# A change to a kernel

A Trainium2 kernel in Tile. Each change is traced through the code before it is run; then its result is given, and at the end why.

## The inputs

From the reference program:

~~~python
D_MODEL = 1024
BATCH = 1
SEQ = 1024
DEPTH = 1
DEC_BATCH = 8
DEC_SEQ = 8
PAST_LEN = 256
PAGE_SIZE = 128
GDN_HEADS = 4
GDN_DK = 128
GDN_DV = 128
GDN_QKV = GDN_HEADS * (2 * GDN_DK + GDN_DV)
CONV_W = 4
GDN_CHUNK = 64
NSA_HEADS = 8
NSA_KV_HEADS = 2
NSA_HD = 64
NSA_REP = NSA_HEADS // NSA_KV_HEADS
CMP_LEN = 32
CMP_STRIDE = 16
SEL_BLOCK = 64
N_SEL = 16
WINDOW = 512
Q_BLOCK = 128
SAMPLE_Q_BLOCK = 1
NSA_KV_W = 2 * NSA_KV_HEADS * NSA_HD
MIX_W = GDN_HEADS * GDN_DV + NSA_HEADS * NSA_HD
D_FF = (8 * D_MODEL + 3 * 256 - 1) // (3 * 256) * 256
IN_SIZES = (GDN_QKV, GDN_HEADS, GDN_HEADS, GDN_HEADS * GDN_DV,
            NSA_HEADS * NSA_HD, NSA_KV_W, NSA_KV_W, NSA_KV_W, 3 * NSA_HEADS)
IN_SPLITS = tuple(int(s) for s in np.cumsum(IN_SIZES)[:-1])
N_IN = sum(IN_SIZES)
NEG_INF = -1e30
FORCE_BONUS = 1e4
EPS = 1e-6
kernel_name = "hybrid_gdn_nsa_decode_step"
~~~

The reference program's inputs, by name, type and shape:

~~~text
x_prompt: float32 [1, 1024, 1024]
x_sample: float32 [8, 8, 1024]
cache_cmp_kv: float32 [1, 20, 128, 2, 2, 64]
cache_slc_kv: float32 [1, 20, 128, 2, 2, 64]
page_table: int32 [8, 2]
cache_win_kv: float32 [1, 8, 256, 2, 2, 64]
state_gdn: float32 [1, 8, 4, 128, 128]
state_conv: float32 [1, 8, 3, 1536]
norm_mix: float32 [1, 1024]
w_in: float32 [1, 1024, 3360]
conv_w: float32 [1, 4, 1536]
gdn_a_log: float32 [1, 4]
gdn_dt_bias: float32 [1, 4]
gdn_norm: float32 [1, 128]
nsa_cmp_w: float32 [1, 32, 2, 64, 64]
nsa_cmp_pe: float32 [1, 32, 2, 64]
nsa_norm: float32 [1, 64]
w_out: float32 [1, 1024, 1024]
norm_ffn: float32 [1, 1024]
w_ffn_in: float32 [1, 1024, 5632]
w_ffn_out: float32 [1, 2816, 1024]
norm_final: float32 [1024]
~~~

## The kernel

This version passes the check below. Parts that the changes do not touch are left out, as marked.

~~~python
from contextlib import ExitStack
import concourse.bass as bass
import concourse.tile as tile
from concourse import mybir
from concourse._compat import with_exitstack
from concourse.masks import make_identity
F32 = mybir.dt.float32
F32R = mybir.dt.float32r
I32 = mybir.dt.int32
BF16 = mybir.dt.bfloat16
AF = mybir.ActivationFunctionType
OP = mybir.AluOpType
PSUM = bass.MemoryType.PSUM
DRAM = bass.MemoryType.DRAM
D = 1024
T = 1024
NSEQ, TS = 8, 8
NS = NSEQ * TS
N_IN = 3360
D_FF = 2816
NFF = D_FF // 128
EPS = 1e-6
NEG = -1e30
# ... lines 24 to 29 stand in the diff
def bc(ap, shape):
    return ap.to_broadcast(shape)
class Piece:
    def __init__(self, name, t0, nt, samples):
        self.name, self.t0, self.nt, self.samples = name, t0, nt, samples
        self.np = nt * 128
        self.n = self.np + (NS if samples else 0)
        k = -(-self.n // 512)
        self.sub = self.n // k
        self.subs = [(i * self.sub, self.sub) for i in range(k)]
        self.tiles = [(t, i * 128, 128) for i, t in enumerate(range(t0, t0 + nt))]
        if samples:
            self.tiles.append((8, self.np, NS))
# ... lines 43 to 49 stand in the diff
    def run(self, us):
        self.left += us
        while self.left > 0 and self.gens:
            self._step()
        self.left = min(self.left, 0.0)
    def drain(self, gen=None):
        while self.gens and (gen is None or gen in self.gens):
            self._step()
    def _step(self):
        self.on = True
        try:
            self.left -= next(self.gens[0])
        except StopIteration:
            self.gens.pop(0)
        self.on = False
@with_exitstack
def hybrid_step(ctx, tc, I, O, NA=4, dbg=None, upto=99, F=()):
    nc = tc.nc
    A = Piece("a", 0, NA, False)
    B = Piece("b", NA, 8 - NA, True)
    def dram(name, shape):
        if dbg is not None and name in dbg:
# ... lines 72 to 74 left out
    consts = ctx.enter_context(tc.tile_pool(name="consts", bufs=1))
    wpool = ctx.enter_context(tc.tile_pool(name="wpool", bufs=1))
    small = ctx.enter_context(tc.tile_pool(name="small", bufs=1))
# ... lines 78 to 80 left out
    main = []
    def note(ins):
        if not fl.on:
            main.append(ins.ins)
    def mm(*a, **k):
        if fl.on and LOW:
# ... lines 87 to 92 left out
    fl = Filler(tc, main)
    FS = dict(F)
    def fill(us, kind="x"):
        fl.run(us * FS.get(kind, 1.0))
# ... lines 97 to 110 left out
    def rsqrt(out, ss, scale, eps, n, tag="rs"):
        t = small.tile([128, 16], F32, name="rs_t", tag=tag, bufs=1 if tag == "rsd" else 4)
        p = ss.shape[0]
        nc.vector.tensor_scalar(t[0:p, 0:n], ss, scale, eps, op0=OP.mult, op1=OP.add)
        nc.gpsimd.tensor_tensor(out, t[0:p, 0:n], mhalf[0:p, 0:n], op=OP.pow)
    def load_w(parts, nk, n, name):
# ... lines 117 to 120 left out
        nc.scalar.activation(hi, raw, AF.Copy)
# ... lines 122 to 124 left out
    def split(hi, lo, src):
        nc.scalar.activation(hi, src, AF.Copy)
# ... lines 127 to 144 left out
    def x_rows(t, c0=0, c1=D):
        if t < 8:
            return I["x_prompt"][0, t * 128:(t + 1) * 128, c0:c1]
        return I["x_sample"].rearrange("s t c -> (s t) c")[:, c0:c1]
    def sumsq(src, ss, m, width):
        scr = small.tile([128, width], F32, name="sq", tag=f"sq{width}", bufs=1)
        nc.scalar.activation(scr[0:m], src, AF.Square, accum_out=ss)
    def norm_T(xt, m, gb, hi, lo, c0, out, dump, ps=pd, st=None, ss=None):
        if ss is None:
            ss = small.tile([128, 1], F32, name="n_ss", tag="n_ss", bufs=2)
            nc.scalar.activation(dump[0:m], xt[0:m], AF.Square, accum_out=ss[0:m])
        r = small.tile([128, 1], F32, name="n_r", tag="n_r", bufs=2)
        rsqrt(r[0:m], ss[0:m], 1.0 / D, EPS, 1, "rsd")
        nc.vector.scalar_tensor_tensor(out[0:m], xt[0:m], r[0:m], gb[0:m], op0=OP.mult, op1=OP.mult)
        for q in range(2):
            if ps is pf:
                fill(1.2, "h")
            pt = ps(name="pt")
            for k in range(4):
                tp(pt[:, k * m:k * m + m], out[0:m, (4 * q + k) * 128:(4 * q + k + 1) * 128],
                                    ident[0:m, 0:m])
            v = pt[:, 0:4 * m].rearrange("p (k m) -> p k m", k=4)
            split(hi[:, 4 * q:4 * q + 4, c0:c0 + m], lo[:, 4 * q:4 * q + 4, c0:c0 + m], v)
        if st is not None and m == NS:
            beside(st, hi[:, :, c0:c0 + m], lo[:, :, c0:c0 + m])
# ... lines 170 to 173 left out
    def make_hT(P, pool, xpool, dpool, tag, bufs):
        hi = pool.tile([128, 8, P.n], F32R, name="hT", tag="hT", bufs=1)
        lo = pool.tile([128, 8, P.n], F32R, name="lT", tag="lT", bufs=1)
        st = pool.tile([128, 8, 2 * NS], F32R, name="sT", tag="sT", bufs=1) if P.samples else None
        for t, c0, m in P.tiles:
            xt = xpool.tile([128, D], F32, name="xt", tag=tag, bufs=bufs)
            nc.sync.dma_start(xt[0:m], x_rows(t))
            if not gb0:
                gb0.append(bcast_row(I["norm_mix"], "gb", small, "gb"))
            dump = dpool.tile([128, D], BF16, name="dump", tag="dump", bufs=1)
            norm_T(xt, m, gb0[0], hi, lo, c0, xt, dump, pf if P is B else pd, st)
        return hi, lo, st
    def right(name):
        return tc.alloc_tile_pool(name=name, bufs=1, side="right", reuse_waits="tile")
    hb, ha, hs = right("hb"), right("ha"), right("hs")
    gb0 = []
    x0 = tc.alloc_tile_pool(name="x0", bufs=1, reuse_waits="tile")
    hT = make_hT(A, ha, x0, x0, "x0", XB)
# ... lines 192 to 199 left out
    nc.gpsimd.affine_select(ramp, ramp, pattern=[[-1, 1024]], compare_op=OP.is_ge, fill=NEG,
# ... lines 201 to 203 left out
    nc.gpsimd.affine_select(wramp, wramp, pattern=[[1, 640]], compare_op=OP.is_gt, fill=NEG,
# ... lines 205 to 207 left out
    nc.vector.tensor_scalar(cramp, cramp, 15.5, None, op0=OP.add)
    nc.gpsimd.affine_select(cramp, cramp, pattern=[[-16, 120]], compare_op=OP.is_ge, fill=NEG,
# ... lines 210 to 221 left out
    nc.gpsimd.affine_select(neg, neg, pattern=[[-1, 128]], compare_op=OP.is_ge, fill=NEG,
# ... lines 223 to 225 left out
    nc.gpsimd.affine_select(negT, negT, pattern=[[1, 128]], compare_op=OP.is_ge, fill=NEG,
# ... lines 227 to 235 left out
    nc.gpsimd.affine_select(neg_s.rearrange("p (s t) -> p s t", t=TS),
                            neg[0:NS, 0:NS].rearrange("p (s t) -> p s t", t=TS),
                            pattern=[[TS, NSEQ], [0, TS]], compare_op=OP.is_ge, fill=NEG,
                            base=TS - 1, channel_multiplier=-1)
    neg_sT = consts.tile([NS, NS], F32, name="neg_sT")
    nc.gpsimd.affine_select(neg_sT.rearrange("p (s t) -> p s t", t=TS),
                            negT[0:NS, 0:NS].rearrange("p (s t) -> p s t", t=TS),
                            pattern=[[-TS, NSEQ], [0, TS]], compare_op=OP.is_ge, fill=NEG,
# ... lines 244 to 263 left out
    for i in range(2):
        cw_row = small.tile([4, 768], F32, name="cw_row", tag="xn", bufs=2)
# ... lines 266 to 289 left out
    kvm = tc.alloc_tile_pool(name="kvm", bufs=1)
# ... lines 291 to 299 left out
    gg, dcs, eds, egs, bes = (kvm.tile([128, 9, 4], F32, name=n) for n in ("gg", "dcs", "eds", "egs", "bes"))
# ... lines 301 to 309 left out
    def kv_rows(br, t, n=1):
# ... lines 311 to 315 left out
    def in_proj(P, hT, pool, pool1):
        hi, lo, st_ = hT
        w_in = I["w_in"][0]
        def feature(c0, evac):
            w = [load_w([(w_in[512 * k:512 * k + 512, c0:c0 + 128], 0)], 4, 128, "wi") for k in range(2)]
            for s0, ns in P.subs:
                acc = pd()
                for k in range(8):
                    wh, wl = w[k // 4]
                    mm3(acc[:, 0:ns], wh[:, k % 4], wl[:, k % 4], hi[:, k, s0:s0 + ns], lo[:, k, s0:s0 + ns],
                        k == 0, k == 7)
                    if k == 7:
                        evac(s0, ns, acc)
                    yield pe_us(3 * ns)
        def token(parts, n, evac):
            w = [load_w([(w_in[256 * k:256 * k + 256, c0:c0 + m], c) for c0, m, c in parts], 2, n, "wt")
                 for k in range(4)]
            for t, c0, m in P.tiles:
                acc = pd()
                for k in range(8):
# ... lines 336 to 338 left out
                    else:
                        rows(acc, n, hi[:, k, c0:c0 + m], lo[:, k, c0:c0 + m], wh[:, k % 2], wl[:, k % 2],
                             k == 0, k == 7)
                    if k == 7:
                        if m == NS:
                            s = pool.tile([NS, 288], F32, name="srow", tag="srow", bufs=1)
                            nc.scalar.activation(s[:, 0:n], acc[NS:2 * NS, 0:n], AF.Copy)
                            nc.vector.tensor_tensor(s[:, 0:n], acc[0:NS, 0:n], s[:, 0:n], op=OP.add)
                            acc = s
                        evac(t, c0, m, acc)
                    yield pe_us((2 if m == NS else 3) * n)
        def evac_small(t, c0, m, acc):
            kv_evac("w", t, m, acc)
            nc.scalar.activation(sm[0:m, t], acc[0:m, 256:288], AF.Copy)
        def kv_evac(br, t, m, acc):
            if t == 8:
                st = Vn[br]
                nc.scalar.activation(st, acc[0:m, 0:256], AF.Copy)
# ... lines 357 to 367 left out
            nc.scalar.activation(st, acc[:, 0:256], AF.Copy)
            nc.sync.dma_start(kv_rows(br, t).rearrange("t c g d -> t (c g d)"), st)
        def part1():
            yield from token([(C_WIN, 256, 0), (C_NG, 24, 256), (C_BA, 8, 280)], 288, evac_small)
            nx = 3 + P.np + (11 * NSEQ if P.samples else 0)
            ny = nx - 3
            for f in range(12):
# ... lines 375 to 379 left out
                def evac(s0, ns, acc, xp=xp, xs=xs):
                    npr = min(ns, P.np - s0)
                    nc.scalar.activation(xp[:, 3 + s0:3 + s0 + npr], acc[:, 0:npr], AF.Copy)
                    if npr < ns:
                        nc.scalar.activation(xs[:, :, 3:11], acc[:, npr:ns].rearrange("p (s t) -> p s t", t=TS),
                                             AF.Copy)
                yield from feature(C_QKV + 128 * f, evac)
# ... lines 387 to 392 left out
                nc.scalar.activation(y, xp[:, 0:ny], AF.Copy, scale=cw[:, f, 0:1])
                for j in range(1, 4):
                    nc.vector.scalar_tensor_tensor(y, xp[:, j:j + ny], cw[:, f, j:j + 1], y, op0=OP.mult, op1=OP.add)
                th = xp[:, 0:ny]
                nc.scalar.activation(th, y, AF.Tanh)
                nc.vector.scalar_tensor_tensor(y, th, 1.0, y, op0=OP.add, op1=OP.mult)
# ... lines 399 to 404 left out
            for q in range(2):
                def evac(t, c0, m, acc, q=q):
                    th = pool1.tile([128, 256], F32, name="gth", tag="gth", bufs=2)
                    nc.scalar.activation(th[0:m], acc[0:m, 0:256], AF.Tanh, scale=0.5)
                    nc.vector.tensor_scalar(th[0:m], th[0:m], 0.5, 0.5, op0=OP.mult, op1=OP.add)
                    nc.vector.tensor_tensor(th[0:m], acc[0:m, 0:256], th[0:m], op=OP.mult)
                    nc.sync.dma_start(gs_d[row0(t):row0(t) + m, 256 * q:256 * q + 256], th[0:m])
                yield from token([(C_GATE + 256 * q, 256, 0)], 256, evac)
        def part2():
            yield from token([(C_SLC, 256, 0)], 256, lambda t, c0, m, acc: kv_evac("s", t, m, acc))
            def cmp_evac(t, c0, m, acc):
                st = pool.tile([128, 256], F32, name="kvst", tag="kvst", bufs=2)
                nc.scalar.activation(st[0:m], acc[0:m, 0:256], AF.Copy)
# ... lines 418 to 420 left out
            yield from token([(C_CMP, 256, 0)], 256, cmp_evac)
            for f in range(4):
                qt = pool.tile([128, P.n], F32, name="qt", tag="y", bufs=2)
                def evac(s0, ns, acc, qt=qt, f=f):
                    nc.scalar.activation(qt[:, s0:s0 + ns], acc[:, 0:ns], AF.Copy, scale=qsc[:, f:f + 1])
                yield from feature(C_NQ + 128 * f, evac)
# ... lines 427 to 429 left out
    def cmp_T(st, dst, sub0):
        fill(0.4, "c")
        pt = pm(name="pct")
        for c in range(2):
            tp(pt[:, 128 * c:128 * c + 128], st[:, 128 * c:128 * c + 128], ident)
        for c in range(2):
            for g in range(2):
                v = pt[64 * g:64 * g + 64, 128 * c:128 * c + 128].rearrange("p (s l e) -> p s l e", s=8, l=8)
                for e in range(2):
                    o = dst[64 * e:64 * e + 64, c, :, g, sub0:sub0 + 8].rearrange("p l s -> p s l")
                    if (g + e) % 2 == 0:
                        nc.scalar.activation(o, v[:, :, :, e], AF.Copy)
                    else:
                        nc.vector.tensor_copy(o, v[:, :, :, e])
    def token_scalars(P):
# ... lines 445 to 451 left out
        nc.vector.tensor_scalar(e, e, 1.0, None, op0=OP.add)
# ... lines 453 to 455 left out
        nc.vector.tensor_scalar(b, b, 1.0, None, op0=OP.add)
        nc.vector.reciprocal(beta[:, t0:t1], b)
        z = tmp(4, "sz")
        nc.vector.tensor_tensor(z, sm[:, t0:t1, 28:32], bc(dtb[:, None, :], [128, n, 4]), op=OP.add)
# ... lines 460 to 464 left out
        nc.vector.tensor_tensor(z, z, u, op=OP.add)
        nc.vector.tensor_tensor(gg[:, t0:t1], z, bc(nega[:, None, :], [128, n, 4]), op=OP.mult)
        for a, b, m, U, same in ((t0, min(t1, 8), 128, umr, bc(ones, [128, 128])), (8, t1, NS, um_sr, same_s)):
            if a < b:
                w = 4 * (b - a)
                p = pm(name="pdc")
                g = gg[0:m, a:b].rearrange("p t h -> p (t h)")
# ... lines 472 to 501 left out
    def u4(pool, name, bufs=1, p=128, n=512, tag=None):
# ... lines 503 to 506 left out
    def gdn_G(gp, t, m):
        NG, NGT = (neg, negT) if m == 128 else (neg_s, neg_sT)
        sc = []
        for i in (1, 0, 2):
            x = gp.tile([128, 4, 128], F32, name="sc", tag="sc" if i else "B", bufs=2 if i else 1)
            nc.sync.dma_start(x[:, :, 0:m], sT_d[4 * i:4 * i + 4, :, row0(t):row0(t) + m].rearrange("f p t -> p f t"))
            sc.append(x)
# ... lines 514 to 522 left out
        pwT = u4(gp, "pwT", tag="A")
        nc.vector.tensor_tensor(h4(pwT, m, m), bc(NGT[0:m, None, 0:m], [m, 4, m]), h4(pw, m, m), op=OP.subtract)
        nc.scalar.activation(pwT[0:m, 0:4 * m], pwT[0:m, 0:4 * m], AF.Exp)
        nc.vector.tensor_tensor(h4(pw, m, m), h4(pw, m, m), bc(NG[0:m, None, 0:m], [m, 4, m]), op=OP.add)
        nc.scalar.activation(pw[0:m, 0:4 * m], pw[0:m, 0:4 * m], AF.Exp)
        kr, qT, vr = sc
        ss = small.tile([128, 8], F32, name="ss", tag="ss8", bufs=2)
        kn, vb = u4(gp, "kn", 2), u4(gp, "vb", 2)
        for i, (x, dst) in enumerate(((kr, kn), (qT, None), (vr, vb))):
# ... lines 532 to 535 left out
            if i < 2:
                for h in range(4):
                    sumsq(p[0:m, 128 * h:128 * h + 128], ss[0:m, 4 * i + h:4 * i + h + 1], m, 128)
            if dst is not None:
                nc.scalar.activation(dst[0:m], p[0:m], AF.Copy)
        r = small.tile([128, 8], F32, name="r8", tag="r8", bufs=2)
        rsqrt(r[0:m], ss[0:m], 1.0, EPS, 8)
        br = small.tile([128, 8], F32, name="br", tag="br", bufs=2)
# ... lines 544 to 560 left out
        be = small.tile([128, 4], F32, name="be", tag="be", bufs=4)
# ... lines 562 to 569 left out
    def gdn_blocks(gp, R):
# ... lines 571 to 592 left out
        for k, src in enumerate((x, xT)):
# ... lines 594 to 599 left out
    def gdn_inverse(gp, R, xz):
# ... lines 601 to 656 left out
        nc.scalar.activation(zv[0:64, :, 64:128], p4[0:64, 0:256].rearrange("p (h d) -> p h d", h=4),
                             AF.Copy, scale=-1.0)
        return Z
    def gdn_out(gp, t, m, po, rq):
        gs = u4(gp, "gs", tag="gs")
        nc.sync.dma_start(gs[0:m], gs_d[row0(t):row0(t) + m])
        ss = small.tile([128, 4], F32, name="oss", tag="oss", bufs=2)
        for h in range(4):
            sumsq(po[0:m, 128 * h:128 * h + 128], ss[0:m, h:h + 1], m, 128)
        nc.vector.tensor_tensor(ss[0:m], ss[0:m], rq[0:m, 4:8], op=OP.mult)
        r = small.tile([128, 4], F32, name="orr", tag="orr", bufs=2)
        rsqrt(r[0:m], ss[0:m], 1.0 / 128, EPS, 4)
        nc.vector.tensor_tensor(r[0:m], r[0:m], rq[0:m, 0:4], op=OP.mult)
        on = u4(gp, "on", tag="nw")
        nc.vector.tensor_tensor(on[0:m], po[0:m], gs[0:m], op=OP.mult)
        nc.vector.tensor_tensor(h4(on, m), h4(on, m), bc(r[0:m, :, None], [m, 4, 128]), op=OP.mult)
        nc.gpsimd.dma_start(mix_d[row0(t):row0(t) + m, 0:512], on[0:m])
    def gdn_chunk(gp, t, R, xz):
# ... lines 675 to 687 left out
        nc.scalar.activation(nw, pw, AF.Copy, scale=-1.0)
# ... lines 689 to 695 left out
        nc.scalar.activation(vn, pu, AF.Copy)
# ... lines 697 to 708 left out
        nc.vector.tensor_tensor(S1, h4(sg, 128), h4(pS, 128), op=OP.add)
        gdn_out(gp, t, 128, po, R["rq"])
    def gdn_sample(gp, R, xz):
# ... lines 712 to 727 left out
        wq = gp.tile([128, 4, NSEQ, 2, TS], F32, name="wq", tag="A", bufs=1)
        nc.scalar.activation(wq[:, :, :, 0], pw[:, 0:4 * m].rearrange("p (h s t) -> p h s t", h=4, t=TS), AF.Copy)
# ... lines 730 to 751 left out
        vn = u4(gp, "vn", tag="A")
        nc.scalar.activation(vn[0:m], pz[0][0:m], AF.Copy)
        nc.vector.tensor_tensor(vn[0:m], pu[0:m], vn[0:m], op=OP.subtract)
        oq = u4(gp, "oq", tag="nw")
        nc.scalar.activation(oq[0:m], pz[1][0:m], AF.Copy)
# ... lines 757 to 762 left out
        nc.vector.tensor_tensor(ot[0:m], po[0:m], oq[0:m], op=OP.add)
        gdn_out(gp, 8, m, ot, R["rq"])
        for s in range(NSEQ):
# ... lines 766 to 774 left out
            nc.vector.tensor_tensor(Ss, Ss, h4(p, 128), op=OP.add)
# ... lines 776 to 778 left out
    def gdn(name, tiles):
        nonlocal gz, Zf_s
        gp = tc.alloc_tile_pool(name="gp" + name, bufs=1, reuse_waits="tile")
# ... lines 782 to 791 left out
        before = None
        for t, c0, m in tiles:
# ... lines 794 to 815 left out
    def compress_prompt(pool, n0, n):
        cwt = load_cmpw(pool, "cmpw")
        s0 = n0 // 8 * 8
        cmpT = pool.tile([128, 2, 8, 2, n0 + n + 1 - s0], F32, name="cmpT", tag="cmpT", bufs=1)
        for t in range(s0 // 8, (n0 + n + 1) // 8):
            st = pool.tile([128, 256], F32, name="cst", tag="cst", bufs=2)
            nc.sync.dma_start(st, kv_rows("c", t).rearrange("t c g d -> t (c g d)"))
            cmp_T(st, cmpT, 8 * t - s0)
        def evac(c, p):
            if c == 0:
                nc.scalar.activation(Kc[0:64, :, n0:n0 + n], p, AF.Identity, bias=pec[:, 0:1])
                t = pool.tile([64, 2, n], F32, name="ckt", tag="ckt", bufs=1)
                nc.vector.tensor_scalar(t, p, pec[:, 0:1], None, op0=OP.add)
                nc.vector.tensor_tensor(Kc[64:128, :, n0:n0 + n], t, Kc[0:64, :, n0:n0 + n], op=OP.subtract)
            else:
                nc.vector.tensor_scalar(cvT[:, :, n0:n0 + n], p, pec[:, 1:2], None, op0=OP.add)
        compress(cwt, cmpT, n0 - s0, n, evac)
# ... lines 833 to 839 left out
    def page_index():
        pt = consts.tile([128, 16], I32, name="pt")
        nc.sync.dma_start(pt, bass.AP(tensor=I["page_table"].tensor, offset=0, ap=[[0, 128], [1, 16]]))
        ptf = consts.tile([128, 16], F32, name="ptf")
        nc.vector.tensor_copy(ptf, pt)
# ... lines 845 to 847 left out
        nc.vector.scalar_tensor_tensor(idx, ptf, 128.0, row, op0=OP.mult, op1=OP.add)
# ... lines 849 to 853 left out
    def compress_sample(pool):
# ... lines 855 to 859 left out
        for c in range(2):
# ... lines 861 to 863 left out
            for e in range(2):
                for hh in range(2):
                    for g in range(2):
                        nc.vector.tensor_copy(sT[64 * e:64 * e + 64, c, :, g, 128 + hh], v[64 * e:64 * e + 64, hh, :, e])
# ... lines 868 to 872 left out
        def evac(c, p):
            nc.vector.tensor_copy(pec[:, c:c + 1], p[:, 0, 128:129])
            nc.vector.tensor_scalar(ct[c], p, pec[:, c:c + 1], None, op0=OP.add)
# ... lines 876 to 883 left out
    def pieces(nt, front):
        k = -(-(front + 128 * nt) // 512)
        out, c = [], 0
        for i in range(k):
            w = 128 * (nt // k + (1 if i >= k - nt % k else 0)) + (front if i == 0 else 0)
            out.append((c, w))
            c += w
        return out
# ... lines 892 to 914 left out
    def attention(tiles, name):
        ap_ = tc.alloc_tile_pool(name="ap" + name, bufs=1, reuse_waits="tile")
        t_end = tiles[-1][0] + 1
        for g in range(2):
# ... lines 919 to 928 left out
            for t, c0, m in tiles:
                attend(ap_, g, t, KV)
        ap_.release()
    def attend(ap_, g, t, KV):
        osb = ap_.tile([128, 256], F32, name="osb", tag="osb", bufs=1)
        qf = ap_.tile([128, 4, 128], F32, name="qf", tag="qf", bufs=1)
        src = q_d[4 * g:4 * g + 4, :, row0(t):row0(t) + 128].rearrange("h d t -> d h t")
        nc.sync.dma_start(qf[0:64], src)
        nc.sync.dma_start(qf[64:128], src)
        qh = ap_.tile([128, 4, 128], F32R, name="qh", tag="qh", bufs=2)
        nc.vector.tensor_copy(qh, qf)
        ql = ap_.tile([64, 4, 128], F32R, name="ql", tag="ql", bufs=1)
        nc.vector.tensor_tensor(ql, qf[0:64], qh[0:64], op=OP.subtract)
        w0 = max(0, t - 4)
        branches = [("s", 0, t + 1, ramp, 896 - 128 * t), ("w", w0 * 128, t + 1 - w0, wramp, 512 - 128 * (t - w0))]
        for hp in range(2):
            pt = {}
            for j in range(2):
                r = 2 * hp + j
                h = 4 * g + r
                slope = 2.0 ** -(h + 1)
                mx = small.tile([128, 8], F32, name="mx", tag="mx", bufs=3)
                sums = small.tile([128, 3], F32, name="sums", tag="sums", bufs=3)
                nkc = min(63, 8 * t + 7)
                for bi, (br, k0, nt, base, b0) in enumerate(branches):
                    K = KV[br][0]
                    front = CF if br == "s" else 0
                    s = ap_.tile([128, 128 * nt], F32, name="s" + br, tag="s" + br, bufs=3)
                    prev = NEG
                    for i, (o, w) in enumerate(pieces(nt, front)):
                        fill(0.3, "S")
                        p = pm(name="psc")
                        mm(p[:, 0:w], qh[:, r], K[:, k0 + o:k0 + o + w], start=True, stop=False)
                        mm(p[:, 0:w], ql[:, r], K[0:64, k0 + o:k0 + o + w], start=False, stop=True)
                        f = 0
                        if front and i == 0:
                            f = front
                            sc = ap_.tile([128, 64], F32, name="sc_", tag="sc_", bufs=3)
                            nc.vector.tensor_tensor_reduce(out=sc[:, 0:nkc], in0=p[:, 0:nkc],
                                                           in1=cramp[:, 56 - 8 * t:56 - 8 * t + nkc], scale=1.0,
                                                           scalar=NEG, op0=OP.add, op1=OP.max, accum_out=mx[:, 6:7])
                            pt["c", j] = (sc, mx[:, 6:7])
                        cur = mx[:, 3 * bi + i:3 * bi + i + 1]
                        d = o + f - front
                        nc.vector.tensor_tensor_reduce(out=s[:, d:d + w - f], in0=p[:, f:w],
                                                       in1=base[:, b0 + d:b0 + d + w - f], scale=1.0,
                                                       scalar=prev, op0=OP.add, op1=OP.max, accum_out=cur)
                        prev = cur
                    pt[br, j] = (s, cur)
                nm = small.tile([128, 3], F32, name="nm", tag="nm", bufs=3)
                co = small.tile([128, 3], F32, name="co", tag="co", bufs=3)
                for bi, br in enumerate("csw"):
                    s, cur = pt[br, j]
                    nc.vector.tensor_scalar(nm[:, bi:bi + 1], cur, -slope, None, op0=OP.mult)
                    e = s[:, 0:nkc] if br == "c" else s
                    nc.scalar.activation(e, e, AF.Exp, scale=slope, bias=nm[:, bi:bi + 1],
                                         accum_out=sums[:, bi:bi + 1])
                nc.vector.reciprocal(co, sums)
                nc.vector.tensor_tensor(co, co, gates[:, t, 3 * h:3 * h + 3], op=OP.mult)
                if t == 0:
                    nc.vector.tensor_tensor(co[:, 0:1], co[:, 0:1], c_valid, op=OP.mult)
                for bi, br in enumerate("csw"):
                    s, _ = pt[br, j]
                    e = s[:, 0:nkc] if br == "c" else s
                    (nc.gpsimd if br == "w" else nc.vector).tensor_scalar(e, e, co[:, bi:bi + 1], None, op0=OP.mult)
            fill(4.0, "P")
            jobs = [("c", 0, nkc, Vc[0:nkc, g])]
            for br, k0, nt, base, b0 in branches:
                for i in range(nt):
                    jobs.append((br, i, 128, KV[br][1][:, k0 // 128 + i].rearrange("p e d -> p (e d)")))
            acc = pacc()
            groups, i = [], 0
            while i < len(jobs):
# ... lines 1002 to 1004 left out
            def values(gi, ph, pl):
                for a, (br, kt, nk, V) in enumerate(groups[gi]):
                    last = gi == len(groups) - 1 and a == len(groups[gi]) - 1
                    c = slice(256 * a, 256 * a + 256)
                    mm(acc[:, 0:256], V, ph[0:nk, c], start=gi == a == 0, stop=False)
                    mm(acc[:, 0:256], V, pl[0:nk, c], start=False, stop=last)
            ready = []
            for gi, two in enumerate(groups):
                kk = two[0][2]
                fill(0.3, "V")
                p = pf(name="ppt")
                for a, (br, kt, nk, V) in enumerate(two):
                    for j in range(2):
                        s = pt[br, j][0]
                        c = 256 * a + 128 * j
                        tp(p[0:nk, c:c + 128], s[:, 128 * kt:128 * kt + nk], ident)
                w = 256 * len(two)
                ph = ap_.tile([128, 512], F32R, name="ph", tag="ph", bufs=2)
                pl = ap_.tile([128, 512], F32R, name="pl", tag="pl", bufs=2)
                split(ph[0:kk, 0:w], pl[0:kk, 0:w], p[0:kk, 0:w])
                ready.append((gi, ph, pl))
                if len(ready) == 2:
                    values(*ready.pop(0))
            for x in ready:
# ... lines 1029 to 1031 left out
            nc.scalar.activation(oT, acc[:, 0:256], AF.Copy)
# ... lines 1033 to 1035 left out
                tp(po[:, 128 * j:128 * j + 128], oT[:, 128 * j:128 * j + 128], ident)
            v = po[:, 0:256].rearrange("p (j e d) -> p j e d", j=2, e=2)
            nc.scalar.activation(osb[:, 128 * hp:128 * hp + 128].rearrange("p (j d) -> p j d", j=2), v[:, :, 0], AF.Copy)
            nc.vector.tensor_tensor(osb[:, 128 * hp:128 * hp + 128].rearrange("p (j d) -> p j d", j=2),
                                    osb[:, 128 * hp:128 * hp + 128].rearrange("p (j d) -> p j d", j=2), v[:, :, 1],
                                    op=OP.add)
        nsa_out(ap_, t, 128, osb, 4 * g, 4)
    def nsa_out(pool, t, m, osb, h0, nh):
        n = 64 * nh
        sq = pool.tile([128, n], F32, name="osq", tag="osq", bufs=1)
        nc.vector.tensor_tensor(sq[0:m], osb[0:m], osb[0:m], op=OP.mult)
        ss = small.tile([128, 8], F32, name="ss8", tag="ss8n", bufs=2)
        nc.vector.tensor_reduce(ss[0:m, 0:nh], sq[0:m].rearrange("p (h d) -> p h d", h=nh), axis=mybir.AxisListType.X,
                                op=OP.add)
        r = small.tile([128, 8], F32, name="r8n", tag="r8n", bufs=2)
        rsqrt(r[0:m, 0:nh], ss[0:m, 0:nh], 1.0 / 64, EPS, nh)
        nc.vector.tensor_tensor(sq[0:m].rearrange("p (h d) -> p h d", h=nh), osb[0:m].rearrange("p (h d) -> p h d", h=nh),
                                bc(r[0:m, 0:nh, None], [m, nh, 64]), op=OP.mult)
        o = 512 + 64 * h0
        nc.gpsimd.dma_start(mix_d[row0(t):row0(t) + m, o:o + n], sq[0:m])
    def sample_attention(sp):
# ... lines 1057 to 1075 left out
        slope = consts.tile([128, 1], F32, name="slope")
# ... lines 1077 to 1085 left out
        nc.vector.tensor_copy(slope, psl[:, 0:1])
        nc.vector.tensor_scalar(nslope, slope, -1.0, None, op0=OP.mult)
# ... lines 1088 to 1097 left out
        nc.vector.tensor_scalar(wbase, base, -256.5, NEG, op0=OP.is_lt, op1=OP.mult)
        nc.vector.tensor_tensor(wbase, wbase, base, op=OP.add)
# ... lines 1100 to 1103 left out
        nc.vector.tensor_scalar(late, kn_t, 0.5, NEG, op0=OP.is_gt, op1=OP.mult)
        nc.vector.tensor_tensor(kn_t, kn_t, late, op=OP.add)
# ... lines 1106 to 1109 left out
        nc.vector.tensor_scalar(cb, cb, tcol, 15.5, op0=OP.subtract, op1=OP.add)
        nc.vector.memset(cb[:, :, 15:16], NEG)
        for a in range(4):
            for dst, src, w in ((nbase, kn_t, TS), (cbase, cb, 16)):
                nc.gpsimd.affine_select(dst[:, a], src, pattern=[[-64, NSEQ], [0, w]], compare_op=OP.is_ge, fill=NEG,
                                        base=128 * a, channel_multiplier=1)
                nc.gpsimd.affine_select(dst[:, a], dst[:, a], pattern=[[64, NSEQ], [0, w]], compare_op=OP.is_ge,
                                        fill=NEG, base=63 - 128 * a, channel_multiplier=-1)
        oacc = pacc(name="oacc")
        for a in range(4):
# ... lines 1120 to 1131 left out
            mx = small.tile([128, 6], F32, name="smx", tag="smx", bufs=1)
            sums = small.tile([128, 3], F32, name="ssum", tag="ssum", bufs=1)
            nm = small.tile([128, 3], F32, name="snm", tag="snm", bufs=1)
            sc = {}
            for bi, br in ((1, "s"), (2, "w")):
# ... lines 1137 to 1143 left out
                nc.scalar.activation(kT, pk, AF.Copy)
# ... lines 1145 to 1152 left out
                nc.vector.tensor_tensor_reduce(out=st[:, 0:256], in0=p[:, 0:256], in1=base if br == "s" else wbase,
                                               scale=1.0, scalar=NEG,
                                               op0=OP.add, op1=OP.max, accum_out=mx[:, 2 * bi:2 * bi + 1])
                nc.vector.tensor_tensor_reduce(out=st[:, 256:320], in0=p[:, 256:320],
                                               in1=nbase[:, a].rearrange("p s t -> p (s t)"), scale=1.0,
                                               scalar=mx[:, 2 * bi:2 * bi + 1], op0=OP.add, op1=OP.max,
                                               accum_out=mx[:, 2 * bi + 1:2 * bi + 2])
                sc[br] = (st, mx[:, 2 * bi + 1:2 * bi + 2], bi)
# ... lines 1161 to 1165 left out
            nc.vector.tensor_tensor_reduce(out=st, in0=p[:, 0:128], in1=cbase[:, a].rearrange("p s n -> p (s n)"),
                                           scale=1.0, scalar=NEG, op0=OP.add, op1=OP.max, accum_out=mx[:, 0:1])
            sc["c"] = (st, mx[:, 0:1], 0)
            for br in "csw":
                st, cur, bi = sc[br]
                nc.vector.tensor_tensor(nm[:, bi:bi + 1], cur, nslope, op=OP.mult)
                nc.scalar.activation(st, st, AF.Exp, scale=slope, bias=nm[:, bi:bi + 1], accum_out=sums[:, bi:bi + 1])
# ... lines 1173 to 1176 left out
            for br in "csw":
                st, cur, bi = sc[br]
                nc.vector.tensor_scalar(st, st, co[:, bi:bi + 1], None, op0=OP.mult)
                fill(0.8, "s")
                pp = pm(name="spp")
                if br == "c":
                    tp(pp[:, 0:128], st, ident)
                    t_ = sp.tile([128, 128], F32, name="spTc", tag="spTc", bufs=1)
                    nc.scalar.activation(t_, pp[:, 0:128], AF.Copy)
                else:
# ... lines 1187 to 1190 left out
                    nc.scalar.activation(t_[:, 0:256], pp[:, 0:256], AF.Copy)
# ... lines 1192 to 1194 left out
            for s in range(2):
# ... lines 1196 to 1201 left out
                for i, (l, r) in enumerate(mms):
                    mm(o, l, r, start=i == 0, stop=i == len(mms) - 1)
        oT = sp.tile([128, 8, NS], F32, name="soT", tag="soT", bufs=1)
        nc.scalar.activation(oT.rearrange("p h (s t) -> p h s t", t=TS),
                             oacc.rearrange("p (s h t) -> p h s t", s=NSEQ, h=8), AF.Copy)
        osb = sp.tile([128, 512], F32, name="sosb", tag="sosb", bufs=1)
        for g in range(2):
# ... lines 1209 to 1212 left out
            nc.scalar.activation(osb[0:NS, 256 * g:256 * g + 256], po[0:NS, 0:256], AF.Copy)
        nsa_out(sp, 8, NS, osb, 0, 8)
    def dense(P, side):
        n = P.n
        psd = pd
        def pool_(nm, sd=side):
            return tc.alloc_tile_pool(name=nm + P.name, bufs=1, side=sd, reuse_waits="tile")
# ... lines 1220 to 1232 stand in the diff
                for k in range(4):
                    tp(pt[:, k * m:k * m + m], mt[0:m, 128 * k:128 * k + 128],
                                        ident[0:m, 0:m])
                v = pt[:, 0:4 * m].rearrange("p (k m) -> p k m", k=4)
                h_ = mh[:, 4 * q:4 * q + 4, c0:c0 + m]
                l_ = ml[:, 4 * q:4 * q + 4, c0:c0 + m]
                nc.scalar.activation(h_, v, AF.Copy, scale=gcol)
                nc.vector.scalar_tensor_tensor(l_, v, gcol, h_.bitcast(F32), op0=OP.mult, op1=OP.subtract)
                if m == NS and q == 1:
                    beside(ms, mh[:, :, c0:c0 + m], ml[:, :, c0:c0 + m])
                yield pe_us(8 * m)
        x1 = {}
        def add_rows(t, m, cs, acc):
            nc.vector.tensor_tensor(x1[t][0:m, cs], acc[0:m, 0:256], x1[t][0:m, cs], op=OP.add)
            if m == NS:
                nc.vector.tensor_tensor(x1[t][0:m, cs], acc[m:2 * m, 0:256], x1[t][0:m, cs], op=OP.add)
        ss4 = small.tile([128, 5, 4], F32, name="f_ss4", tag="f_ss4", bufs=1)
        def squares(t, m, i, q, cs, dump):
            nc.scalar.activation(dump, x1[t][0:m, cs], AF.Square, accum_out=ss4[0:m, i, q:q + 1])
        def total(m, i):
            s1 = small.tile([128, 1], F32, name="f_s", tag="n_ss", bufs=2)
            nc.vector.tensor_reduce(s1[0:m], ss4[0:m, i], axis=mybir.AxisListType.X, op=OP.add)
            return s1
        for t, c0, m in P.tiles:
            x1[t] = xp_.tile([128, D], F32, name=f"x1{t}", tag=f"x1{t}", bufs=1)
            nc.sync.dma_start(x1[t][0:m], x_rows(t))
        for q in range(4):
            cs = slice(256 * q, 256 * q + 256)
            w = [load_w([(I["w_out"][0, 256 * k:256 * k + 256, cs], 0)], 2, 256, "wo") for k in range(4)]
            for t, c0, m in P.tiles:
                acc = psd("acc_o")
                for k in range(8):
                    wh, wl = w[k // 2]
                    if m == NS:
                        rows_s(acc, 256, ms[:, k], wh[:, k % 2], wl[:, k % 2], k == 0, k == 7)
                    else:
                        rows(acc, 256, mh[:, k, c0:c0 + m], ml[:, k, c0:c0 + m], wh[:, k % 2], wl[:, k % 2],
# ... lines 1270 to 1277 stand in the diff
        hl = mp_.tile([128, 8, n], F32R, name="hl", tag="ml", bufs=1)
        hs_ = mp_.tile([128, 8, 2 * NS], F32R, name="hs_", tag="ms", bufs=1) if P.samples else None
# ... lines 1280 to 1287 stand in the diff
            squares(t, m, i, q, cs, y[:, cs])
            if q < 3:
                return
            r = small.tile([128, 1], F32, name="f_r", tag="n_r", bufs=2)
            s1 = total(m, i)
            rsqrt(r[0:m], s1[0:m], 1.0 / D, EPS, 1, "rsd")
            nc.vector.scalar_tensor_tensor(y, x1[t][0:m], r[0:m], gf[0:m], op0=OP.mult, op1=OP.mult)
            dst = O["y_p"][0, t * 128:(t + 1) * 128] if t < 8 else O["y_s"].rearrange("s t c -> (s t) c")
            nc.sync.dma_start(dst, y)
        w1 = I["w_ffn_in"][0]
# ... lines 1298 to 1305 stand in the diff
                gs = gp_.tile([128, 2 * NS], F32R, name="gs", tag="gs", bufs=5) if P.samples else None
                wg = [load_w([(w1[512 * k:512 * k + 512, 128 * f:128 * f + 128], 0)], 4, 128, "wg") for k in range(2)]
# ... lines 1308 to 1315 stand in the diff
                        for k in range(8):
                            wh, wl = w[k // 4]
                            mm3(acc[:, 0:ns], wh[:, k % 4], wl[:, k % 4], hh[:, k, s0:s0 + ns], hl[:, k, s0:s0 + ns],
                                k == 0, k == 7)
                            if k < 7:
                                yield pe_us(3 * ns)
                        ac.append(acc)
                        if w is wg:
                            yield pe_us(3 * ns)
                    th = gp_.tile([128, P.sub], F32, name="th", tag="th", bufs=2)
                    nc.scalar.activation(th, ac[0][:, 0:ns], AF.Tanh, scale=0.5)
                    nc.vector.scalar_tensor_tensor(th, th, 1.0, ac[0][:, 0:ns], op0=OP.add, op1=OP.mult)
                    nc.vector.scalar_tensor_tensor(th, th, 0.5, ac[1][:, 0:ns], op0=OP.mult, op1=OP.mult)
                    split(gh[:, s0:s0 + ns], gl[:, s0:s0 + ns], th)
                    if P.samples and s0 + ns == n:
                        beside(gs, gh[:, P.np:n], gl[:, P.np:n])
                    yield pe_us(3 * ns)
                gts.append((gh, gl, gs))
            if final:
                gf = bcast_row(I["norm_final"], "gf", small, "gb")
                ys = [mp_.tile([128, k, D], F32, name="ys", tag=g, bufs=1) for k, g in ((2, "mh"), (3, "ml"))]
            def load(q):
                w = []
                for i in range(0, nf, 2):
                    k = min(2, nf - i)
                    r0 = 128 * (f0 + i)
# ... lines 1342 to 1344 left out
            for q, tile_ in ([(q, x) for x in P.tiles for q in range(4)] if final else
                             [(q, x) for q in range(4) for x in P.tiles]):
                t, c0, m = tile_
                cs = slice(256 * q, 256 * q + 256)
                if final:
                    w = ws[q]
                elif c0 == 0:
                    w = load(q)
                acc = psd("acc_d")
                for i in range(nf):
                    wh, wl = w[i // 2]
                    gh, gl, gs = gts[i]
                    if m == NS:
                        rows_s(acc, 256, gs, wh[:, i % 2], wl[:, i % 2], i == 0, i == nf - 1)
                    else:
                        rows(acc, 256, gh[:, c0:c0 + m], gl[:, c0:c0 + m], wh[:, i % 2], wl[:, i % 2],
                             i == 0, i == nf - 1)
                    if i == nf - 1:
                        add_rows(t, m, cs, acc)
                        if final:
                            finish(t, m, c0 // 128, q, cs)
                    yield pe_us(512 if m == NS else 768)
        gp_.release()
        mp_.release()
        xp_.release()
        if P is B:
            lp_.release()
    def conv_states():
        pst = pd(name="pst")
        for i in range(2):
            srows = small.tile([24, 768], F32, name="srows", tag="xn", bufs=2)
# ... lines 1376 to 1380 left out
    def conv_out(pool):
        for i in range(3):
# ... lines 1383 to 1386 left out
            nc.scalar.activation(cno, p[0:27], AF.Copy)
# ... lines 1388 to 1396 left out
    a1, a2 = in_proj(A, hT, ha, hs)
    for _ in a1:
        pass
    fl.add(a2)
    hT = make_hT(B, hb, small, hs, "xn", 2)
    hs.release()
    with_pool("cpa", compress_sample)
    token_scalars(A)
    def project_b():
        ha.release()
        conv_states()
        ib = right("ib")
        b1, b2 = in_proj(B, hT, ib, ib)
        yield from b1
        def rest():
            conv_out(ib)
            for i, us in enumerate(b2):
                yield us
                if i == HOLD:
                    break
            def rest2():
                yield from b2
# ... lines 1419 to 1421 left out
        fl.add(rest())
    later = []
    pb = fl.add(project_b())
    gdn("a", A.tiles)
    fl.drain(a2)
    with_pool("cpp", compress_prompt, 0, 8 * NA - 1)
    attention(A.tiles, "a")
    fl.drain()
    fl.add(later[0])
    token_scalars(B)
    nc.gpsimd.dma_start(sm_d, gates[0:NS, 8])
    da = dense(A, "right")
    fl.add(da)
    gdn("b", B.tiles)
    nc.gpsimd.dma_start(O["gdn_p"][0, 0].rearrange("h k v -> k h v"), S[0])
    for s in range(NSEQ):
        nc.gpsimd.dma_start(O["win_s"][0, s, 0:248], I["cache_win"][0, s, 8:256])
    while len(fl.gens) > 1:
        fl._step()
# ... lines 1441 to 1447 stand in the diff
_INS = [("x_prompt", "x_prompt"), ("x_sample", "x_sample"), ("cache_cmp", "cache_cmp_kv"), ("cache_slc", "cache_slc_kv"),
        ("page_table", "page_table"), ("cache_win", "cache_win_kv"), ("state_gdn", "state_gdn"),
        ("state_conv", "state_conv"), ("norm_mix", "norm_mix"), ("w_in", "w_in"), ("conv_w", "conv_w"),
        ("gdn_a_log", "gdn_a_log"), ("gdn_dt_bias", "gdn_dt_bias"), ("gdn_norm", "gdn_norm"), ("cmp_w", "nsa_cmp_w"),
        ("cmp_pe", "nsa_cmp_pe"), ("nsa_norm", "nsa_norm"), ("w_out", "w_out"), ("norm_ffn", "norm_ffn"),
        ("w_ffn_in", "w_ffn_in"), ("w_ffn_out", "w_ffn_out"), ("norm_final", "norm_final")]
_OUTS = [("y_p", (1, 1024, 1024)), ("y_s", (8, 8, 1024)), ("cmp_p", (1, 1, 1024, 2, 2, 64)),
# ... lines 1455 to 1457 left out
def kernel(**inputs):
    import numpy as _np
    import concourse.bacc as _bacc
    from concourse.bass_utils import run_bass_kernel_spmd as _run
    nc = _bacc.Bacc("TRN2", target_bir_lowering=False, num_devices=1)
    arrays, I, O = {}, {}, {}
# ... lines 1464 to 1466 left out
        I[short] = nc.dram_tensor(f"in_{short}", a.shape, mybir.dt.from_np(a.dtype), kind="ExternalInput").ap()
# ... lines 1468 to 1472 left out
    return tuple(r.results[0][f"out_{short}"] for short, _ in _OUTS)
~~~

## The check

Each version is built for the chip and then run in the instruction-level simulator with its race detector on. The run must end, and the outputs must be finite and agree with the reference within bounds. A version can fail by a data race, a semaphore race, a deadlock, NaN or inf, wrong values, a read of memory that it has not written, or a refusal by the build. The simulator fills memory that was never written with NaN and refuses most reads of bytes that still belong to an earlier tile. Tile gives a tile its slot at its first write; tiles of one tag take their slots in the order in which the code first writes them, while other ready work may be reordered; a deadlock over slots is found when the kernel is built.

## Change 1, to the kernel above

~~~diff
--- before.py
+++ after.py
@@ -24,6 +24,7 @@
 C_QKV, C_BA, C_GATE, C_NQ, C_CMP, C_SLC, C_WIN, C_NG = 0, 1536, 1544, 2056, 2568, 2824, 3080, 3336
 WR = 2
 XB = 4
+FB = 2
 LOW = 200
 HOLD = 110
 FF_CHUNKS = ((0, 4), (4, 4), (8, 4), (12, 4), (16, 4), (20, 2))
@@ -43,7 +44,7 @@
 class Filler:
     def __init__(self, tc, main):
         self.gens, self.left = [], 0.0
-        self.tc, self.main, self.on = tc, main, False
+        self.tc, self.main, self.on, self.mark = tc, main, False, False
     def add(self, gen):
         self.gens.append(gen)
         return gen
@@ -1220,13 +1221,13 @@
         lp_ = small if P is A else pool_("ld")
         xp_ = pool_("x1")
         mp_ = pool_("mh")
-        gp_ = pool_("gg", "right")
+        gp_ = pool_("gg", "right") if P is A else None
         mh = mp_.tile([128, 8, n], F32R, name="mh", tag="mh", bufs=1)
         ml = mp_.tile([128, 8, n], F32R, name="ml", tag="ml", bufs=1)
         ms = mp_.tile([128, 8, 2 * NS], F32R, name="ms", tag="ms", bufs=1) if P.samples else None
         for t, c0, m in P.tiles:
             for q in range(2):
-                mt = (gp_ if P is A else lp_).tile([128, 512], F32, name="mt", tag="gh" if q else "gl", bufs=5 if P is A else 2)
+                mt = (gp_ if P is A else lp_).tile([128, 512], F32, name="mt", tag=("gh" if q else "gl") if P is A else "mt0", bufs=5 if P is A else 4)
                 nc.sync.dma_start(mt[0:m], mix_d[row0(t):row0(t) + m, 512 * q:512 * q + 512])
                 gcol = gdn_gcol if q == 0 else nsa_gcol
                 pt = (psd if P is A else pf)(name="pt")
@@ -1270,8 +1271,9 @@
                              k == 0, k == 7)
                     if k == 7:
                         add_rows(t, m, cs, acc)
-                        th = gp_.tile([128, P.sub], F32, name="th", tag="th", bufs=2)
-                        squares(t, m, c0 // 128, q, cs, th[0:m, 0:256])
+                        if P is B:
+                            sq = lp_.tile([128, 256], F32, name="sq", tag="mt0", bufs=4)
+                            squares(t, m, c0 // 128, q, cs, sq[0:m])
                     yield pe_us(512 if m == NS else 768)
         gb = bcast_row(I["norm_ffn"], "gb", lp_, "gb")
         hh = mp_.tile([128, 8, n], F32R, name="hh", tag="mh", bufs=1)
@@ -1280,8 +1282,10 @@
         def norms(c0_, c1_):
             for t, c0, m in P.tiles:
                 if c0_ <= c0 < c1_:
+                    if P is B:
+                        fl.run(FB)
                     xn = small.tile([128, D], F32, name="xn", tag="xn", bufs=2)
-                    norm_T(x1[t], m, gb, hh, hl, c0, xn, xn, st=hs_, ss=total(m, c0 // 128))
+                    norm_T(x1[t], m, gb, hh, hl, c0, xn, xn, st=hs_, ss=total(m, c0 // 128) if P is B else None)
                     yield pe_us(16 * m)
         def finish(t, m, i, q, cs):
             y = ys[i // 2][0:m, i % 2] if i < 4 else ys[1][0:m, 2]
@@ -1298,8 +1302,15 @@
         w2 = I["w_ffn_out"][0]
         ys = None
         for f0, nf in FF_CHUNKS:
+            if P is A and f0 + nf == NFF:
+                fl.mark = True
             gts = []
             final = f0 + nf == NFF
+            if f0 == 0:
+                yield from norms(0, P.subs[0][1])
+                if P is B:
+                    fl.drain()
+                    gp_ = pool_("gg", "right")
             for f in range(f0, f0 + nf):
                 gh = gp_.tile([128, n], F32R, name="gh", tag="gh", bufs=5)
                 gl = gp_.tile([128, n], F32R, name="gl", tag="gl", bufs=5)
@@ -1308,8 +1319,8 @@
                 wu = [load_w([(w1[512 * k:512 * k + 512, D_FF + 128 * f:D_FF + 128 * f + 128], 0)], 4, 128, "wu")
                       for k in range(2)]
                 for s0, ns in P.subs:
-                    if f == 0:
-                        yield from norms(-(-s0 // 128) * 128 if s0 else 0, s0 + ns)
+                    if f == 0 and s0:
+                        yield from norms(-(-s0 // 128) * 128, s0 + ns)
                     ac = []
                     for w in (wg, wu):
                         acc = psd("acc_f")
@@ -1441,7 +1452,8 @@
     with_pool("cpb", compress_prompt, 8 * NA - 1, 64 - 8 * NA)
     attention(B.tiles[:-1], "b")
     with_pool("sp", sample_attention)
-    fl.drain()
+    while fl.gens and not fl.mark:
+        fl._step()
     kvm.release()
     for _ in dense(B, "left"):
         pass
~~~

### Trace

1. Hunks in order.
- `FB = 2` is a new constant.
- `Filler` gains the flag `mark`, initially False.
- `dense`: `gp_` opens at once only for A. B's `mt` stays in `lp_`, now with tag `mt0`, 4 bufs.
- w_out loop: A no longer calls `squares`. B calls it with a dump `sq` of tag `mt0`.
- `norms`: B calls `fl.run(FB)` before each tile. A passes `ss=None`, B passes `total(...)`.
- Chunk loop: A sets `fl.mark` at (20,2). The first `norms` is hoisted before the `f` loop. B then drains the filler and opens `gp_` on the right.
- The `f == 0` norms call is now limited to `s0 > 0`.
- The driver's `fl.drain()` becomes stepping until `fl.mark`.

2. Names. `FB` is module level and is read in `norms`. `fl` is bound in `hybrid_step` before any generator runs. `gp_` for B is None until the chunk loop. Its reads before that are the `mt` line, which picks `lp_` for B, and the old `th` line in the w_out loop, which is gone. `gh`, `gl`, `gs` and `th` come after the assignment in the generator body, so no None is used.

3. Shapes of `sq`. It is [128,256] F32 under tag `mt0`, beside `mt` at [128,512], so slots are sized to the larger: 2048 bytes by 4. `squares(..., sq[0:m])` writes [m,256] from `x1[t][0:m, cs]`, also [m,256]. SBUF to SBUF on ScalarE, legal. `mt` is last read by the transposes, so the slots rotate freely.

4. A's norm. With `ss=None`, `norm_T` writes `dump[0:m]` (= `xn`) by Square, with the sum into `ss[0:m]`, then overwrites `out` (= `xn`) from `xt` (= `x1[t]`). A same-tile WAW, ordered by Tile; `ss` is written before `rsqrt` reads it. Values agree with the old sum of four quarters. Closed by `accum_out=ss[0:m]`.

5. Hoisted norms. A: NA=4, n=512, one sub, so `norms(0, 512)` covers c0 = 0,128,256,384. B: np=512, n=576, k=2, sub=288. `norms(0, 288)` uses `P.subs[0][1]` = 288 and takes c0 = 0,128,256. The second call, s0=288, rounds to 384 and takes 384 and 512. The first sub reads columns 0..287, of which 256..287 come from the tile at 256. All columns are written before use.

6. When does A stop? The driver loop runs `_step` until `fl.mark`. A sets it at f0=20, before that chunk's first yield. If A is still short of that chunk when `sample_attention` returns, the step crosses the mark and ends at a yield inside the matmuls of f=20 (k=0, `if k < 7: yield`). So A stands before the final chunk's down projection and before any `finish`. If the fills had already exhausted A, nothing would overlap. The fill budget of gdn is in left-out lines, but the attention fills printed (0.3 per score piece, 4.0 per pair, 0.3 per value group, 16 pairs for B's tiles) make roughly 150 us. A's projections are about 22·16·1536 + 22·16·768 + 128·768, over 900k matmul columns, hence several hundred microseconds at one column per cycle of 2.4 GHz. A remainder is likely, and the added `fl.run(FB)` and `fl.drain()` in B exist for it.

7. What do A and B now share while both are open? Pools `xp_`, `mp_` are separate (A right, B left). B's `gb` lies in `ld`, A's `gf` in `small`. Shared in `small`: `xn` (written by B's norms), `n_ss` and `n_r` (2 bufs, short lives), `rsd`, and `ss4 = small.tile([128, 5, 4], F32, name="f_ss4", tag="f_ss4", bufs=1)`. The last is one slot with one tile per `dense` call, and each tile lives long.

8. Lives of the two `ss4` tiles. A's: its w_out writes have been removed (`if P is B`), and its norms pass None. So its first write is in `finish`, `squares(t, m, i, q, cs, y[:, cs])`, in chunk (20,2). B's: first write in its w_out loop, q=0, first tile; reads in `norms` through `total`; written and read again in B's own `finish` in chunk (20,2), up to t=8, q=3.

9. Order of first writes. A is parked before `finish` (step 6). `dense(B)` then emits `mt`, w_out and `squares`. `pf`/`psd` in the `mt` loop are allocations; the printed fill for `pf` sits in `norm_T`, where B here uses the default `pd`. The first filler call printed in B is `fl.run(FB)` in `norms`, after all 4·5 = 20 B `squares`. So B's `ss4` takes the only slot first, although A's `tile()` call came earlier, since the slot goes at first write.

10. Can A's tile then get the slot? B's tile is released after its last accessor, `total(m, i)` for t=8 in B's final chunk. A's `squares` in `finish` therefore waits for B's end. Does B's end need A's `finish`? During `fl.run(FB)` or at the latest `fl.drain()`, A's instructions are emitted and its right pools released. Only then comes `gp_ = pool_("gg", "right")`.

11. Addresses. A's right stack starts with `xp_`: four x1 tiles of 4096 bytes, 16384 bytes. By then `hb`, `ha`, `hs` and `ib` should be gone (some release lines are left out). B's `gp_` opens on the same side: gh 5·2304 + gl 5·2304 + gs 5·512 + th 2·1152 = 27904 bytes. That exceeds 16384 bytes, so it covers the x1 tiles of A and part of A's `mp_`, where `ys` lives in `mh`/`ml`. A's `finish` reads `x1[t]` in `squares` and in the final `scalar_tensor_tensor`, and writes `ys`.

12. The cycle: A's `squares` waits for the `f_ss4` slot; the slot waits for B's final `total`; that depends on B's FFN through `gh`/`gl`; those wait, under `reuse_waits="tile"`, for A's x1 tiles; those wait for A's `squares`. Reordering other ready work opens no edge here, because each member waits for a release or for another member to finish, and the slots of `f_ss4` go in the order in which the code first writes its tiles. No extra slot exists: `bufs=1`.

13. Variant: if A were already within `finish` at the mark, A's `ss4` would be first and B's `squares` would wait for A's last `total`. Whether B's transposes then hold `pd` slots ahead of A's `acc_d` depends on pool lines left out. Step 6 makes this case less likely than stopping at the mark.

14. Other places. Space: B's left pools are about 20480 + 40960 + 12288, A's right pools 16384 + 32768 + 24576, total 147456 bytes. Of the roughly 208 KiB per partition that the Trainium skill gives on its SBUF page, the rest must hold `consts`, `small` and `wpool`, which cannot be summed here. A's `gf` reuses `small` tag `gb` after A's last norm, with B's `gb` in `ld`, so it does not clash. `mix_d` rows of B are read after the attention and gdn writers, tracked by Tile.

15. Weighing. The deadlock over `f_ss4` is met on every schedule if A is still before its final down projection at the mark, which is what the new driver loop is made to produce. A space refusal cannot be formed from the printed lines. The forecast is a slot deadlock found when the kernel is built: A's and B's `f_ss4` in one slot, with B's first write now ahead of A's.

Verdict before the run: it deadlocks (chance of passing: 14 in 100).

### Result

The version deadlocked.

~~~text
DeadlockException: Deadlock detected!
Tile gf_21954 (needed by I-21955, InstDMACopy from kernel.py::173) is waiting for a slot of tag 'gb' of pool 'small' (bufs=1); all of that tag's slots are held by gf_17016.
Tile f_ss4_7960 (needed by I-17052, InstActivation from kernel.py::1252) is waiting for a slot of tag 'f_ss4' (without tag= or offset=, a tile's tag is its name) of pool 'small' (bufs=1); all of that tag's slots are held by f_ss4_16172.
Tile wuh_17430 (needed by I-17431, InstActivation from kernel.py::122) is waiting for a slot of tag 'wh' of pool 'wpool' (bufs=6); all of that tag's slots are held by wgh_17231, wgh_17237, wgh_17418, wgh_17424, wuh_17243, wuh_17249.
Tile wgr_17557 (needed by I-17558, InstDMACopy from kernel.py::120) is waiting for a slot of tag 'wr' of pool 'wpool' (bufs=2); all of that tag's slots are held by wur_17428, wur_17434.
If the tiles on a line above must be live at the same time, raise bufs= for their tag or give some of them another tag.
  line 1482, in kernel: with tile.TileContext(nc) as tc:
~~~

## Trying a fix

Steps 8 to 12 found it: f_ss4_7960, needed by A's squares at I-17052, waits in `small` (bufs=1) for B's f_ss4_16172. The gf, wuh and wgr lines follow. Each piece needs its own slot; `lp_` gives one, being `small` for A and `ld` for B.

~~~diff
--- before.py
+++ after.py
@@ -1248,5 +1248,5 @@
             if m == NS:
                 nc.vector.tensor_tensor(x1[t][0:m, cs], acc[m:2 * m, 0:256], x1[t][0:m, cs], op=OP.add)
-        ss4 = small.tile([128, 5, 4], F32, name="f_ss4", tag="f_ss4", bufs=1)
+        ss4 = lp_.tile([128, 5, 4], F32, name="f_ss4", tag="f_ss4", bufs=1)
         def squares(t, m, i, q, cs, dump):
             nc.scalar.activation(dump, x1[t][0:m, cs], AF.Square, accum_out=ss4[0:m, i, q:q + 1])
~~~

A's squares then need no slot of B's, so A's finish can end, release gf_17016 and the right-hand pools, and let B's gh and gl be written. B's weight tiles follow. `ld` opens before `x1` and is released last, so it spans every use. It grows by 80 bytes before padding, and space left beside `consts`, `small` and `wpool` is unknown. A second PSUM or weight slot cycle is possible but less likely, because the message names none. Chance of passing: 84 in 100.

The patched version passed the check.

The run confirms that separate slots for `ss4` end the deadlock, and that the layout fits with 80 bytes more, before padding, in `ld`; the patched version was not run on a chip. The patch cures the fault for the check and gives up none of the change. "because the message names none" is false for weights: it lists waits on `wh` and `wr`, and the pass shows that these only followed from the first cycle. B's `gf` still follows A's in one slot, a wait that this run shows can end.

## Why change 1 failed

The deciding rule is stated with the check: a tile gets its slot at its first write, not at its `tile()` call. A's `ss4` lost its early writer when `squares` in the w_out loop came under `if P is B`, so its first write moved to `finish`, which the new driver loop leaves until B is under way.

B's last `total` waits in turn for B's `gh` and `gl`, whose pool opens on the right after A's pools there are released. By step 11's count it covers A's x1 tiles, which A's `finish` still reads. This return link is inferred from the printed allocations, since some release lines are left out.

Before the change, `fl.drain()` emitted all of A's uses before `dense(B, "left")` began, so one slot of `f_ss4` was enough.

On a chip. The build stops while the instructions are being ordered, so no program exists and nothing reaches a chip.

The trace in hindsight. The forecast was right. Steps 8 to 12 decided it: one slot, B's first write ahead of A's, release only at B's last `total`, and that `total` waiting for A's `finish`. The pass bears this out, since only the pool of `ss4` was altered.

Step 14 overlooks that B's `gf` is taken from the same `small` tag by `bcast_row(I["norm_final"], "gf", small, "gb")`, so B's waits for A's; step 7's list of what A and B share omits it too. With `ss4` apart, A's `finish` can release that slot, and the patched version passed with the sharing kept.

The deadlock settles step 6's doubt: A had not reached `finish` when B's squares were emitted, so step 13's variant did not occur. Step 6 left gdn's fills, which stand in left-out lines, uncounted, and step 11's address overlap leaned on unseen releases; the message does not name that link. The pass settles the space doubt in step 14. The byte sums 27904 and 147456 recount correctly.

To carry over. When a change lets two calls of one generator overlap, list each tag that both take from a shared pool and that has fewer slots than the tiles the two may hold at once, and compare the order of first writes with what the first holder needs before its last use.
